# A change to a kernel

A Trainium2 kernel in Tile. Each change is traced through the code before it is run; then its result is given, and at the end why.

## The inputs

From the reference program:

~~~python
D_MODEL = 1024
BATCH = 1
SEQ = 1024
DEPTH = 1
D_MIX = 2 * D_MODEL
ATTN_WIDTH = D_MIX // 2
V_HEAD_DIM = 128
QK_HEAD_DIM = V_HEAD_DIM // 2
ATTN_HEADS = ATTN_WIDTH // V_HEAD_DIM
Q_WIDTH = ATTN_HEADS * 2 * QK_HEAD_DIM
K_WIDTH = ATTN_HEADS * 2 * QK_HEAD_DIM
V_WIDTH = ATTN_HEADS * V_HEAD_DIM
LRU_WIDTH = D_MIX - ATTN_WIDTH
LRU_BLOCKS = 8
LRU_BLOCK = LRU_WIDTH // LRU_BLOCKS
LRU_C = 8.0
CONV_WIDTH = 4
Q_BLOCK = 128
NORM_EPS = 1e-6
IN_SPLITS = (Q_WIDTH, K_WIDTH, V_WIDTH, ATTN_WIDTH, LRU_WIDTH, LRU_WIDTH)
D_IN_PROJ = sum(IN_SPLITS)
SPLIT_POINTS = tuple(int(v) for v in np.cumsum(IN_SPLITS)[:-1])
SSD_D_INNER = 1024
SSD_HEAD_DIM = 64
SSD_HEADS = SSD_D_INNER // SSD_HEAD_DIM
SSD_GROUPS = 2
SSD_STATE = 128
SSD_CONV = 4
SSD_CHUNK = 128
SSD_CONV_DIM = SSD_D_INNER + 2 * SSD_GROUPS * SSD_STATE
ATTN_HEAD_DIM = 128
ATTN_HEADS_PER_GROUP = 4
DILATED_GROUPS = ((128, 1), (512, 4), (2048, 16))
ATTN_WIDTH_2 = ATTN_HEADS_2 * ATTN_HEAD_DIM
EPS = 1e-6
def setup_inputs(seed=0):
    out = dict(first_inputs(seed))
    for name, value in second_inputs(seed + 1).items():
        if name != "x":
            out[name + "_2"] = value
    return out
def setup_inputs(seed=0):
    import zlib
    import numpy as np
    out = dict(_drawn_inputs(seed))
    spreads = {}
    factors = {'lambda_q1': 3.446,
     'lambda_q2': 8.0,
     'b_rgate': 8.0,
     'b_igate': 8.0,
     'b_ada_2': 3.487,
     'conv_b_2': 8.0,
     'd_skip_2': 8.0,
     'ssd_norm_w_2': 5.191,
     'q_norm_w_2': 8.0,
     'k_norm_w_2': 8.0,
     'pool_scale_2': 4.861}
    for name, (base, spread) in spreads.items():
        noise = np.random.default_rng([zlib.crc32(name.encode()), seed]).standard_normal(out[name].shape)
        drawn = base * np.exp(spread * noise) if base else spread * noise
        out[name] = __import__('jax').numpy.asarray(drawn.astype(out[name].dtype))
    for name, factor in factors.items():
        out[name] = (out[name] * factor).astype(out[name].dtype)
    return out
~~~

## The kernel

This version passes the check below. Parts that the changes do not touch are left out, as marked.

~~~python
import math
from contextlib import ExitStack
import numpy as np
import concourse.bass as bass
import concourse.tile as tile
from concourse import mybir
from concourse._compat import with_exitstack
from concourse.masks import make_identity
F32 = mybir.dt.float32
F32R = mybir.dt.float32r
AF = mybir.ActivationFunctionType
ALU = mybir.AluOpType
AX = mybir.AxisListType
P = 128
S = 1024
D = 1024
NT = S // P
# ... lines 18 to 33 left out
def tile_kernel(ctx, tc, A, out):
    nc = tc.nc
    dma = nc.sync.dma_start
    pool = ctx.enter_context(tc.tile_pool(name="sb", bufs=1))
    PS = []
    def psum_pool(name):
        if PS:
            PS.pop().close()
        PS.append(ExitStack())
        return PS[-1].enter_context(tc.tile_pool(name=name, bufs=1, space=bass.MemoryType.PSUM))
    psum = psum_pool("ps")
    dram = ctx.enter_context(tc.tile_pool(name="dr", bufs=1, space=bass.MemoryType.DRAM))
    BUFS = {"H": 16, "W": 16, "ex": 4, "ga": 2}
    def g(tag, name, dt=F32, shape=(P, 1024)):
        return pool.tile(list(shape), dt, name=name, tag=tag, bufs=BUFS[tag])
    def hslot(name, shape=(P, 1024)):
        return g("H", name, F32R, shape)
    def wt(name, dt=F32, shape=(P, 512)):
        return pool.tile(list(shape), dt, name=name, tag="wt", bufs=5)
# ... lines 53 to 57 left out
    def small(name, w=8, tag="sm"):
        if w > 8:
            return pool.tile([P, w], F32, name=name, tag="smx", bufs=2)
        return pool.tile([P, w], F32, name=name, tag=tag, bufs=SB[tag])
    ps_ring = [0, ("mm",)]
    def mm_ps(name):
# ... lines 64 to 69 left out
        return psum.tile([P, 512], F32, name=name, tag="mm", bufs=2)
    def s_ps(name):
        return psum.tile([P, 1024], F32, name=name, tag="s", bufs=2)
    def t_ps(name):
        return psum.tile([P, 512], F32, name=name, tag="t", bufs=2)
    def const(name, w, dt=F32):
        return pool.tile([P, w], dt, name=name, bufs=1)
    def load_w(src, kg, n, name="w"):
        wr = pool.tile([P, kg, n], F32, name=name + "r", tag="wr", bufs=2)
        dma(wr, src)
        wh = pool.tile([P, kg, n], F32R, name=name + "h", tag="wh", bufs=3)
        wl = pool.tile([P, kg, n], F32R, name=name + "l", tag="wl", bufs=3)
        split(wh, wl, wr)
        return wh, wl
    def split(hi, lo, src):
        nc.scalar.activation(hi, src, AF.Copy)
        nc.vector.tensor_tensor(lo, src, hi.bitcast(F32), op=ALU.subtract)
# ... lines 87 to 101 left out
    def stream(items, xh, xl, at=3):
        step, late = 0, []
        for load, hf, post in items:
            wh, wl = load()
# ... lines 106 to 119 left out
        for _, x in late:
# ... lines 121 to 128 left out
    def adv(gen, n):
        for _ in range(n):
            next(gen, None)
    def mm3(pp, sh, sl, mh, ml, first, last):
        nc.tensor.matmul(pp, sh, mh, start=first, stop=False)
        nc.tensor.matmul(pp, sh, ml, start=False, stop=False)
        nc.tensor.matmul(pp, sl, mh, start=False, stop=last)
# ... lines 136 to 140 left out
    ident = const("ident", P)
# ... lines 142 to 149 left out
    for hf in range(2):
        xn = []
        for tt in range(4):
            t = hf * 4 + tt
            xt = g("W", "xt")
# ... lines 155 to 169 left out
    def softplus(dst, z, T):
        e, r, r2, acc = T
# ... lines 172 to 181 left out
        nc.vector.tensor_tensor(acc, acc, r, op=ALU.mult)
        nc.vector.scalar_tensor_tensor(dst, z, 0.0, acc, op0=ALU.max, op1=ALU.add)
# ... lines 184 to 203 left out
    def load_split_H(src, kg, n, tag="H", name="wo"):
        wr = pool.tile([P, kg, n], F32, name=name + "r", tag="wr", bufs=2)
        dma(wr, src)
        wh, wl = g(tag, name + "h", F32R, (P, kg, n)), g(tag, name + "l", F32R, (P, kg, n))
        split(wh, wl, wr)
        return wh, wl
# ... lines 210 to 214 left out
    def ada(j, ta="W", tr="ga"):
        acc = g(ta, "ada")
        for k in range(8):
            wr = g(tr, "adar")
# ... lines 219 to 282 left out
    ps_ring[1] = ("mm", "s")
    for n in range(8):
        if n == 7:
            hd_f, hd_t = diff_heads(0)
            adv(hd_f, 64)
        wh, wl = load_w(A["w1t"][32 + n], 8, P, "wx")
        xl_ = g("ex", "xlru", F32, (P, 1028))
        nc.vector.memset(xl_[:, 0:3], 0.0)
        for hf in range(2):
            pp = proj_T(wh, wl, hh, hl, hf, "plx")
            nc.scalar.activation(xl_[:, 3 + hf * 512:3 + hf * 512 + 512], pp, AF.Copy)
        xc = g("W", "xc")
# ... lines 295 to 302 left out
        for hf in range(2):
# ... lines 304 to 312 left out
        rg, gi = g("W", "rg"), g("W", "gi")
        for q, dst, bias in ((0, rg, "b_r"), (1, gi, "b_i")):
            for hf in range(2):
                c = slice(hf * 512, hf * 512 + 512)
                ws = slice(q * P, q * P + P)
# ... lines 318 to 323 left out
        nc.scalar.activation(th, rg, AF.Tanh, scale=sp8[:, n:n + 1])
        nc.scalar.activation(rg, rg, AF.Exp, scale=nsp8[:, n:n + 1])
# ... lines 326 to 330 left out
        nc.vector.tensor_tensor(gi, gi, xc, op=ALU.mult)
        nc.vector.tensor_tensor(gi, gi, m2, op=ALU.mult)
        hs = g("W", "hs")
        nc.vector.tensor_tensor_scan(hs, rg, gi, 0.0, op0=ALU.mult, op1=ALU.add)
# ... lines 335 to 345 left out
    ps_ring[1] = ("mm",)
# ... lines 347 to 349 left out
    def front(T, i):
# ... lines 351 to 355 left out
        for e in range(2):
# ... lines 357 to 367 left out
            ex = g("ex", "exp")
# ... lines 369 to 378 left out
    def back(T, F, osb, oss, r0):
# ... lines 380 to 392 left out
        def prod(lo, n_, wth, wtl):
            for b in range(0, n_, P):
                vb = vt[lo // 512][:, b // P]
                nc.tensor.matmul(po[:, 0:256], wth[:, b:b + P], vb, start=lo + b == 0, stop=False)
                nc.tensor.matmul(po[:, 0:P], wtl[:, b:b + P], vb[:, 0:P], start=False, stop=lo + b + P == ext)
# ... lines 398 to 407 left out
        t3 = w1("t3")[:, 0:P]
        nc.scalar.activation(t3, oc, AF.Square, scale=r[:, 0:1], accum_out=oss[:, ii:ii + 1])
# ... lines 410 to 417 left out
        pt = t_ps("oT")
# ... lines 419 to 425 left out
    def w_out_lru():
        W, Y = [[], []], {}
        def unit(t, hf):
            c = slice(hf * 512, hf * 512 + 512)
            yh, yl = Y[t]
            pp = mm_ps("pwo")
            for k in range(8):
                wh, wl = W[hf][k // 2]
# ... lines 434 to 441 left out
        for hf in range(2):
            for kp in range(4):
                wr = pool.tile([P, 2, 512], F32, name="wor", tag="wr", bufs=2)
                dma(wr, A["w_out"][8 + 2 * kp:10 + 2 * kp, :, 0, hf * 512:hf * 512 + 512].rearrange("k p f -> p k f"))
                wh, wl = (hslot("woh", (P, 2, 512)) for _ in range(2))
                split(wh, wl, wr)
                W[hf].append((wh, wl))
# ... lines 449 to 451 left out
        for hf in range(2):
            for t in range(3):
                yield from unit(t, hf)
        for t in range(3, NT):
            load_y(t)
            for hf in range(2):
                yield from unit(t, hf)
    NONE = iter(())
    bk, fin = NONE, NONE
    for h in range(8):
        T = hd_t
        if h < 7:
            hd_f, hd_t = diff_heads(h + 1)
        else:
            hd_f = w_out_lru()
        ga = g("ga", "gat")
        dma(ga, ga_dr[h])
        for i in range(8):
            if i % 4 == 0:
                osb = wt("osb")
                acc = (osb, small("oss", 4, "sl"), small("r0", 4, "sl"))
            adv(bk, 1)
            F = front(T, i)
            adv(hd_f, 4)
            adv(bk, 1)
            adv(hd_f, 4)
            adv(bk, 1)
            if i % 4 == 1:
                adv(fin, 2)
            if i % 4 == 0 and h + i:
                fin = finish(*pend)
                adv(fin, 1)
            bk = back(T, F, *acc)
            if i % 4 == 3:
                pend = (h, ga, i // 4, *acc)
    adv(hd_f, 4)
    adv(bk, 1)
    adv(hd_f, 2)
    adv(bk, 1)
    adv(hd_f, 2)
    adv(bk, 1)
    adv(hd_f, 4)
    fin = finish(*pend)
    adv(fin, 1)
    adv(hd_f, 8)
    adv(fin, 1)
    ps_ring[1] = ("mm", "s")
    adv(hd_f, 200)
    def to_hT(xns, t0, dh, dl, s_, b_):
        for kp in range(4):
            pt = t_ps("hT")
            for q in range(2):
                for i in range(2):
                    nc.tensor.transpose(pt[:, q * 256 + i * P:q * 256 + i * P + P],
                                        xns[i][:, (kp * 2 + q) * P:(kp * 2 + q) * P + P], ident)
            for q in range(2):
# ... lines 508 to 510 left out
                nc.scalar.activation(dh[k][:, c], pq, AF.Identity, scale=s_[:, k:k + 1], bias=b_[:, k:k + 1])
# ... lines 512 to 514 left out
    W = [load_split_H(A["w_out"][k], 1, 1024, "W") for k in range(8)]
    pg = g("ga", "pg")
# ... lines 517 to 520 left out
    for t in range(NT):
        yh, yl = load_w(yA_dr[t // 4][:, :, (t % 4) * P:(t % 4) * P + P], 8, P, "y")
        pps = [mm_ps("pwo") for _ in range(2)]
        out_rows(pps, yh, yl, W, 8)
# ... lines 525 to 527 left out
        yp = g("ex", "yp")
        dma(yp, yp_dr[t])
        xt = g("ga", "xt")
        dma(xt, A["x"][t * P:(t + 1) * P, :])
        for hf in range(2):
            c = slice(hf * 512, hf * 512 + 512)
            nc.vector.tensor_tensor(yp[:, c], yp[:, c], pps[hf], op=ALU.add)
        xn = g("ex", "xn")
        ss = small("ss", 1)
        nc.scalar.activation(xn, yp, AF.Square, accum_out=ss)
        rs = rstd_of(ss, D, 1, "n1")
        nc.vector.scalar_tensor_tensor(yp, yp, rs, pg, op0=ALU.mult, op1=ALU.mult)
        nc.vector.tensor_tensor(yp, yp, xt, op=ALU.add)
        dma(x1_dr[t], yp)
        ss2 = small("ss", 1)
        nc.scalar.activation(xn, yp, AF.Square, accum_out=ss2)
        rs2 = rstd_of(ss2, D, 1, "n2")
        nc.vector.tensor_scalar(xn, yp, rs2, None, op0=ALU.mult)
        xns.append(xn)
# ... lines 547 to 549 left out
    s2, b2, g2 = const("s2", 8), const("b2", 8), const("g2", 8)
# ... lines 551 to 554 left out
    hconv = vec[:, o_:o_ + 60]
    nc.vector.tensor_scalar(hconv, hconv, 0.5, None, op0=ALU.mult)
    xs_dr = [dram.tile([P, 8, P], F32, name=f"xs{c}") for c in range(8)]
    zs_dr = [dram.tile([P, 4, 256], F32, name=f"zs{c}") for c in range(8)]
    ys_dr = dram.tile([P, 8, S], F32, name="ys")
    th_dr = [dram.tile([P, S], F32, name=f"th{m}") for m in range(24)]
    g1_dr = dram.tile([P, D], F32, name="g1")
    BC = [g("W", "BC", F32, (P, 4, 256)) for _ in range(4)]
    ada_n = {}
    def xbc(m):
        wh, wl = load_w(A["w2x"][m], 8, P, "wx2")
        xl_ = g("ex", "xlru", F32, (P, 1028))
        nc.vector.memset(xl_[:, 0:3], 0.0)
        for hf in range(2):
            pp = proj_T(wh, wl, h2h, h2l, hf, "px2")
            nc.scalar.activation(xl_[:, 3 + hf * 512:3 + hf * 512 + 512], pp, AF.Copy)
            yield xl_
    first = [xbc(m) for m in (8, 9)]
    for x in first:
        next(x)
    to_hT(*turn)
    for m in (8, 9, 10, 11, 0, 1, 2, 3, 4, 5, 6, 7):
        if m in (8, 9):
            xl_ = next(first[m - 8])
# ... lines 579 to 586 stand in the diff
        th = g("ex", "th2")
        nc.scalar.activation(th, xc, AF.Tanh)
        if m >= 8:
            for q in range(4):
                c = slice(q * 256, q * 256 + 256)
                nc.vector.scalar_tensor_tensor(BC[q][:, m - 8], th[:, c], 1.0, xc[:, c], op0=ALU.add, op1=ALU.mult)
        else:
            nc.vector.scalar_tensor_tensor(xc, th, 1.0, xc, op0=ALU.add, op1=ALU.mult)
            if m in (0, 2, 4, 6):
                j = {0: 3, 2: 4, 4: 5, 6: 2}[m]
                ada_n[j] = ada(j, "W", "W")
            if m in (2, 4, 6):
                j = {2: 3, 4: 4, 6: 5}[m]
                ada_cols(ada_n[j], j, {3: b2, 4: s2, 5: g2}[j])
            for hf in range(2):
                pt = t_ps("xsT")
                for q in range(4):
                    nc.tensor.transpose(pt[:, q * P:q * P + P], xc[:, hf * 512 + q * P:hf * 512 + q * P + P], ident)
                xo = wt("xo")
                nc.scalar.activation(xo, pt, AF.Copy)
# ... lines 607 to 610 left out
    bro = g("ga", "brow")
    dma(bro[0:1], A["b_ada_row"][2048:3072].unsqueeze(0))
    nc.vector.tensor_tensor(ag[0:1], ag[0:1], bro[0:1], op=ALU.add)
    for hf in range(2):
        c = slice(hf * 512, hf * 512 + 512)
        pp = t_ps("pg1")
        nc.tensor.matmul(pp, ones, ag[:, c], start=True, stop=True)
        go = wt("g1o")
        nc.scalar.activation(go, pp, AF.Copy, scale=0.5)
# ... lines 620 to 623 left out
    for zb in range(4):
        if zb == 0:
            wz = []
            for kk in range(4):
                wr = pool.tile([P, 2, 272], F32, name="wz0", tag="wr", bufs=2)
                dma(wr, A["w2z0"][kk])
                tg = "W"
                w0h, w0l = g(tg, "wz0h", F32R, (P, 2, 272)), g(tg, "wz0l", F32R, (P, 2, 272))
                split(w0h, w0l, wr)
                for j in range(2):
                    wz.append((w0h[:, j], w0l[:, j]))
            nn = 272
        else:
            nn = 256
            wz = []
            for kh in range(2):
                a, b = load_w(A["w2z"][zb - 1, kh], 4, 256, "wz")
                for j in range(4):
                    wz.append((a[:, j], b[:, j]))
        for t in range(NT):
            pp = mm_ps("pz")
            tc_ = slice(t * P, t * P + P)
            for k in range(8):
                mm3(pp[:, 0:nn], h2h[k][:, tc_], h2l[k][:, tc_], wz[k][0], wz[k][1], k == 0, k == 7)
            zt, zo = w1("zt"), w1("zo")
            nc.scalar.activation(zt, pp[:, 0:256], AF.Tanh, scale=0.5)
# ... lines 650 to 653 left out
    tmpx = g("ex", "dtt", F32, (P, 8, P))
    softplus(dt, dt, [tmpx[:, i] for i in range(4)])
    Aneg = small("Aneg", 16)
# ... lines 657 to 661 left out
    pa = t_ps("pac")
# ... lines 663 to 669 left out
    pr = t_ps("pacT")
    nc.tensor.transpose(pr[:, 0:P], acum, ident)
    acr = w1("acr")
    nc.vector.tensor_copy(acr[:, 0:P], pr[:, 0:P])
    ac_dr = dram.tile([8, 2, 8, P], F32, name="acT")
# ... lines 675 to 677 left out
    def gate_tile(m):
        wh, wl = load_w(A["w2g"][m], 8, P, "wgt")
        for hf in range(2):
            pp = mm_ps("pgt")
            c = slice(hf * 512, hf * 512 + 512)
            for k in range(KD):
                mm3(pp, wh[:, k], wl[:, k], h2h[k][:, c], h2l[k][:, c], k == 0, k == KD - 1)
            to = gt("gto")
            nc.scalar.activation(to, pp, AF.Tanh, scale=0.5)
            dma(th_dr[m][:, c], to)
    ps_ring[1] = ("mm",)
    st = g("W", "st")
    sth = stl = None
    def ssd_end(c, yv, rs):
# ... lines 692 to 694 left out
        yT = g("ga", "yT", F32, (P, 8, P))
        for kh in range(2):
            pt = t_ps("ysT")
            for k in range(4):
                nc.tensor.transpose(pt[:, k * P:k * P + P], yv[:, (kh * 4 + k) * P:(kh * 4 + k) * P + P], ident)
# ... lines 700 to 702 left out
    end = None
    for c in range(8):
        q, o = c // 2, (c % 2) * P
        xs = g("ex", "xs", F32, (P, 16, 64))
        dma(xs.rearrange("p h e -> p (h e)"), xs_dr[c].rearrange("p a b -> p (a b)"))
        zs = g("ga", "zs")
        dma(zs, zs_dr[c].rearrange("p a b -> p (a b)"))
        ch = slice(c * 16, c * 16 + 16)
        X = g("ex", "X", F32, (P, 16, 64))
        nc.vector.tensor_tensor(X, xs, bc_h(dt[:, ch], 64), op=ALU.mult)
        XHL = [g("W", "XHL", F32R, (P, 8, 2, 64)) for _ in range(2)]
        for gg in range(2):
            hs_ = slice(gg * 8, gg * 8 + 8)
            nc.scalar.activation(XHL[gg][:, :, 0], X[:, hs_], AF.Copy)
# ... lines 717 to 725 left out
        pt = t_ps("pcb")
# ... lines 727 to 738 left out
        for gg in range(2):
# ... lines 740 to 764 left out
            if c < 7:
# ... lines 766 to 770 left out
                else:
                    s3 = st[:, gc].rearrange("p (h e) -> p h e", h=8)
# ... lines 773 to 783 left out
        end = (c, yv, rs)
# ... lines 785 to 791 left out
    def dilated_heads(hd):
# ... lines 793 to 816 left out
        def qk_post(z):
            col = qsc if z == 0 else V("k_norm")
            raws = []
            def post(pp, hf):
# ... lines 821 to 829 left out
                def late():
# ... lines 831 to 838 left out
                    yield
# ... lines 840 to 842 left out
                    nc.vector.scalar_tensor_tensor(sq, raw, col, sq, op0=ALU.mult, op1=ALU.mult)
                    yield
                    split(perm_out(QK[z][0], hf), perm_out(QK[z][1], hf), perm_in(sq))
                return late()
            return post
        def items():
            tc.keep_in_program_order(nc.scalar.preload_act_table_set("natural_log_exp_and_others"))
            for j, post in ((12 + hd, qk_post(0)), (24 + hd, qk_post(1)), (hd, v_post)):
                yield from halves(lambda j=j: load_w(A["w2h"][j], 8, P, "wq2"), post)
        return items, VT, QK
    def merge(j, ot):
        os_ = [ot]
        for i in range(2):
            o_ = g("ex", "og", F32, (P, 8, 130))
            dma(o_, og_dr[i][j].rearrange("(b p) f -> p b f", p=P))
            os_.append(o_)
        ns = [o_[:, :, 128] for o_ in os_]
        ls = [o_[:, :, 129] for o_ in os_]
        mn, den, tm_ = small("mn"), small("den"), small("tmm")
# ... lines 862 to 864 left out
        for i in range(3):
            e_ = small("E")
            E.append(e_)
# ... lines 868 to 879 left out
        yield
        for hf in range(2):
            pt = t_ps("yaT")
            for tt in range(4):
                nc.tensor.transpose(pt[:, tt * P:tt * P + P], ot[:, hf * 4 + tt, 0:P], ident)
            yo = wt("yo")
            nc.scalar.activation(yo, pt, AF.Copy)
# ... lines 887 to 889 left out
    def all_heads():
        for hd in ORDER:
            items, VT, QK = dilated_heads(hd)
            heads[hd] = (VT, QK)
            yield from items()
        yield from u_items()
    us = []
    def u_post(pp, hf):
        if hf == 0:
            us.append(g("W", "u"))
        nc.scalar.activation(us[-1][:, hf * 512:hf * 512 + 512], pp, AF.Copy)
    def u_items():
        for i in range(8):
            yield from halves(lambda i=i: load_w(A["w2u"][i], 8, P, "wu"), u_post)
    psum = psum_pool("psc")
    hd_f = stream(all_heads(), h2h, h2l, 6)
    adv(hd_f, 48)
    def front2(hd, b, s, bias, ot):
        gi = hd // 4
        (qh, ql), (kh, kl) = heads[hd][1]
        two = (gi == 0 and b > 0) or (gi == 1 and b % 2 == 1)
        n_ = 256 if two else P
        kb0 = b - 1 if two else b
# ... lines 913 to 919 left out
        nc.vector.tensor_tensor_reduce(se, se, bias[:, 256 - n_:256], -1.0, -NEG,
                                       op0=ALU.add, op1=ALU.min, accum_out=nm)
        ex = w1("ex2")
        nc.scalar.activation(ex[:, 0:n_], se, AF.Exp, bias=nm, scale=-1.0, accum_out=ot[:, b, 129:130])
        return n_, kb0, ex
    def back2(hd, b, s, ot, F):
        n_, kb0, ex = F
        VT = heads[hd][0]
        pt, po = s[:, 256:256 + n_], s[:, 0:256]
        for kk in range(0, n_, P):
            nc.tensor.transpose(pt[:, kk:kk + P], ex[:, kk:kk + P], ident)
        wth, wtl = w1("wth2", F32R), w1("wtl2", F32R)
        split(wth[:, 0:n_], wtl[:, 0:n_], pt)
        yield
# ... lines 934 to 941 left out
        gi, j = hd // 4, hd % 4
        if gi == 1:
# ... lines 944 to 946 left out
        if gi == 2:
# ... lines 948 to 950 left out
        if gi == 0:
            pend.append((hd, ot))
    pend, flight, mg = [], [], NONE
    for hd in ORDER:
        bias = gt("bias", F32, (P, 256))
        dma(bias, A["bias2"][:, hd])
        ot = g("ex", "ot", F32, (P, 8, 130))
        for b in range(8):
            sb_ = psum.tile([P, 512], F32, name="s2", tag="b", bufs=4)
            flight.append(back2(hd, b, sb_, ot, front2(hd, b, sb_, bias, ot)))
            adv(hd_f, 2)
            if len(flight) > 1:
                adv(flight[-2], 1)
            adv(hd_f, 2)
            if len(flight) > 2:
                adv(flight.pop(0), 1)
            if b == 2 and pend:
                mg = merge(*pend.pop())
                adv(mg, 1)
            if b == 5:
                adv(mg, 1)
# ... lines 972 to 977 stand in the diff
    psum = psum_pool("psd")
    ps_ring[1] = ("mm", "s")
    pool_h, pool_l = [], []
    invc = const("invc", 16)
    dma(invc, A["invc"])
    for gi in range(4):
        w = 2 << gi
        wm = [pool.tile([P, 2, 256], d_, name="wm", tag="wt", bufs=5) for d_ in (F32, F32R, F32R)]
        dma(wm[0], A["w_mix"][gi])
        split(wm[1], wm[2], wm[0])
        pooled = us[gi * 2:gi * 2 + 2]
        for u in pooled:
            pads = [g("ex", "up", F32, (P, 1040)) for _ in range(min(gi + 1, 2))]
            for p_ in pads:
                nc.vector.memset(p_[:, 0:16], 0.0)
            cur = pads[0]
            nc.vector.tensor_copy(cur[:, 16:17], u[:, 0:1])
            nc.vector.tensor_tensor(cur[:, 17:1040], u[:, 1:1024], u[:, 0:1023], op=ALU.add)
            for j in range(1, gi + 1):
                nx = pads[j % 2]
                nc.vector.tensor_tensor(nx[:, 16:1040], cur[:, 16:1040], cur[:, 16 - (1 << j):1040 - (1 << j)], op=ALU.add)
                cur = nx
# ... lines 1000 to 1006 stand in the diff
            tg = "W" if gi < 3 else "H"
            pool_h.append(g(tg, "plh", F32R))
            pool_l.append(g(tg, "pll", F32R))
        for hf in range(2):
            c = slice(hf * 512, hf * 512 + 512)
            ph = []
            for i in range(2):
                a, b = gt("ph", F32R), gt("pl", F32R)
                split(a, b, pooled[i][:, c])
                ph.append((a, b))
            for i in range(2):
                pp = t_ps("pmx")
                ws = slice(i * P, i * P + P)
                for k in range(2):
                    mm3(pp, wm[1][:, k, ws], wm[2][:, k, ws], ph[k][0], ph[k][1], k == 0, k == 1)
                m = gi * 2 + i
                nc.scalar.activation(pool_h[m][:, c], pp, AF.Copy, scale=V("pool_scale", m))
                nc.vector.scalar_tensor_tensor(pool_l[m][:, c], pp, V("pool_scale", m),
                                               pool_h[m][:, c].bitcast(F32), op0=ALU.mult, op1=ALU.subtract)
    def load_res(src, tag):
        wr = pool.tile([P, S], F32, name="resr", tag="wr", bufs=2)
        dma(wr, src)
        a, b = g(tag, "resh", F32R), g(tag, "resl", F32R)
        split(a, b, wr)
# ... lines 1031 to 1037 stand in the diff
        mx = g("ex", "mx")
        if src is not None:
            dma(mx, src)
        for hf in range(2):
            c = slice(hf * 512, hf * 512 + 512)
            if src is None:
                nc.vector.scalar_tensor_tensor(mx[:, c], sg[:, c], 1.0, pps[hf], op0=ALU.add, op1=ALU.mult)
            else:
                nc.vector.scalar_tensor_tensor(sg[:, c], sg[:, c], 1.0, pps[hf], op0=ALU.add, op1=ALU.mult)
                nc.vector.tensor_tensor(mx[:, c], mx[:, c], sg[:, c], op=ALU.add)
        if dst is not None:
            dma(dst, mx)
        return mx
    def proj_res(wk, xh, xl, name):
        pps = []
        for hf in range(2):
            pp = mm_ps(name)
            c = slice(hf * 512, hf * 512 + 512)
            n_ = len(xh)
            for k in range(n_):
                mm3(pp, wk[k][0], wk[k][1], xh[k][:, c], xl[k][:, c], k == 0, k == n_ - 1)
            pps.append(pp)
        return pps
    for m in range(8):
        wh, wl = load_w(A["w_po"][m], 8, P, "wpo")
        pps = proj_res([(wh[:, k], wl[:, k]) for k in range(8)], pool_h, pool_l, "ppo")
        mixing(m, 2, pps, None, mix_dr[m])
        if m == 1:
            ya = [load_res(ya_dr[j], "H") for j in range(4)]
        if m == 3:
            ys = [load_res(ys_dr[:, k], "W" if k % 2 else "H") for k in range(4)]
    for mp in range(4):
        wh, wl = load_w(A["w_ao"][mp], 4, 256, "wao")
        for i in range(2):
            ws = slice(i * P, i * P + P)
            pps = proj_res([(wh[:, k, ws], wl[:, k, ws]) for k in range(4)], [x[0] for x in ya],
# ... lines 1074 to 1088 stand in the diff
        for kp in range(4):
            if kp % 2 == 0:
                s = s_ps("hT")
            pt = s[:, kp % 2 * 512:kp % 2 * 512 + 512]
            for q in range(2):
                for i in range(2):
                    nc.tensor.transpose(pt[:, q * 256 + i * P:q * 256 + i * P + P],
                                        xns[i][:, (kp * 2 + q) * P:(kp * 2 + q) * P + P], ident)
            for q in range(2):
                k = kp * 2 + q
                nc.scalar.activation(raw3[k][:, t0 * P:t0 * P + 256], pt[:, q * 256:q * 256 + 256], AF.Identity,
                                     scale=s2[:, k:k + 1], bias=b2[:, k:k + 1])
    def part(name, k, src, tag):
        x = g(tag, "h3p", F32R, (P, 2, 512))
        split(x[:, 0], x[:, 1], src)
        h3[name, k] = x
    xns, turn = [], None
# ... lines 1106 to 1116 stand in the diff
            to_raw(*turn)
            turn = None
            if t == 4:
# ... lines 1120 to 1126 stand in the diff
            c = slice(hf * 512, hf * 512 + 512)
# ... lines 1128 to 1134 stand in the diff
        rs = rstd_of(ss, D, 1, "n3")
        nc.vector.tensor_scalar(xn, xt, rs, None, op0=ALU.mult)
        xns.append(xn)
# ... lines 1138 to 1144 stand in the diff
            ra, rb = (g("ga", "wf", F32, (P, 2, 512)) for _ in range(2))
        else:
            ra, rb = (pool.tile([P, 2, 512], F32, name="wf", tag="wr", bufs=2) for _ in range(2))
        dma(ra, A["w_ff1"][n, :, 0:2])
        dma(rb, A["w_ff1"][n, :, 2:4])
        a11, a12, a21, a22 = ra[:, 0], ra[:, 1], rb[:, 0], rb[:, 1]
        cnt = [0]
        def part_w(src):
            tg = ("wh", "wl")[cnt[0] % 2]
            cnt[0] += 1
            x = pool.tile([P, 2, 512], F32R, name="wfp", tag=tg, bufs=3)
            split(x[:, 0], x[:, 1], src)
            return x
        def prod(src, b):
            w = part_w(src)
            bank = mm_ps("pf1")
            for k in range(4):
                ks = slice(k * P, k * P + P)
                x = h3[b, k]
                mm3(bank, w[:, 0, ks], w[:, 1, ks], x[:, 0], x[:, 1], k == 0, k == 3)
            return bank
        tt = nc.vector.tensor_tensor
        o1, o2 = g("ex", "hid1"), g("ex", "hid2")
        c11, c12, c21, c22 = (o[:, i * 512:i * 512 + 512] for o in (o1, o2) for i in range(2))
        def square(o):
            nc.scalar.activation(o, o, AF.Relu)
            nc.scalar.activation(o, o, AF.Square)
        nc.scalar.activation(c12, prod(a11, "b11"), AF.Copy)
        tt(c11, c12, prod(a12, "b21"), op=add)
        square(c11)
        yield
        s3 = gt("s3")
        tt(s3, a11, a21, op=sub)
# ... lines 1178 to 1255 stand in the diff
    A = {}
    def cols(v):
        return np.asarray(v).reshape(-1, P).T
    def tm(w, m0, m1):
        K = w.shape[0]
        w = w[:, m0 * P:m1 * P]
        return np.ascontiguousarray(w.reshape(K // P, P, m1 - m0, P).transpose(2, 1, 0, 3))
    parts = {
        "pre_g": cols(f["pre_norm_g"][0]), "conv_w": cols(f["conv_w"][0]), "conv_b": cols(f["conv_b"][0]),
        "b_r": cols(f["b_rgate"][0]), "b_i": cols(f["b_igate"][0]), "lru_lam": cols(f["lru_lambda"][0]),
        "subln": cols(f["subln_g"][0]),
        "c": cols(f["c_2"][0]), "b_ada": cols(f["b_ada_2"][0]), "n1": cols(f["norm1_w_2"][0]),
        "n2": cols(f["norm2_w_2"][0]), "conv_w2": cols(f["conv_w_2"][0]), "conv_b2": cols(f["conv_b_2"][0]),
        "dt_bias": np.broadcast_to(f["dt_bias_2"][0], (P, 16)), "a_log": np.broadcast_to(f["a_log_2"][0], (P, 16)),
        "d_skip": np.broadcast_to(f["d_skip_2"][0], (P, 16)), "ssd_norm": cols(f["ssd_norm_w_2"][0]),
# ... lines 1271 to 1273 left out
    A["lam4"] = np.broadcast_to(np.concatenate([f[k][0] for k in ("lambda_q1", "lambda_k1", "lambda_q2", "lambda_k2")]),
                                (P, 256))
    vec = np.zeros((P, NVEC), np.float32)
    for n, v in parts.items():
# ... lines 1278 to 1282 left out
    A["w_out"] = np.ascontiguousarray(f["w_out"][0].reshape(16, P, 1, 1024))
# ... lines 1284 to 1286 left out
    A["w_ri"] = np.concatenate([f["w_rgate"][0], f["w_igate"][0]], axis=2)
    A["cmask"] = np.where(np.arange(P)[None, :] <= np.arange(P)[:, None], 0.0, NEG).astype(np.float32)
    w2 = f["w_in_2"][0]
    def tok(w, n, kg):
        return np.ascontiguousarray(w.reshape(8 // kg, kg, P, n).transpose(0, 2, 1, 3))
    A["w2x"] = tm(w2[:, 1024:2560], 0, 12)
    A["w2z0"] = tok(np.concatenate([w2[:, 0:256], w2[:, 2560:2576]], axis=1), 272, 2)
    A["w2z"] = np.stack([tok(w2[:, i * 256:(i + 1) * 256], 256, 4) for i in (1, 2, 3)])
    A["w2h"] = np.concatenate([tm(w2[:, o:o + 1536], 0, 12) for o in (5648, 2576, 4112)])
    A["w2u"] = tm(w2[:, 7184:8208], 0, 8)
    A["w2g"] = tm(w2[:, 8208:11280], 0, 24)
    A["w_mix"] = np.ascontiguousarray(f["w_pool_mix_2"][0].reshape(4, 2, P, 256).transpose(0, 2, 1, 3))
    A["w_po"] = tm(f["w_pool_out_2"][0], 0, 8)
    A["w_so"] = tm(f["w_ssd_out_2"][0], 0, 8)
    A["w_ao"] = np.ascontiguousarray(f["w_attn_out_2"][0].reshape(4, P, 4, 256).transpose(2, 1, 0, 3))
# ... lines 1302 to 1308 stand in the diff
    A["bias2"] = alibi_tables()
    return A
def alibi_tables():
    def pow2(k):
        start = 2.0 ** (-8.0 / k)
        return [start ** (i + 1) for i in range(k)]
    slopes = np.sort(np.asarray(pow2(8) + pow2(16)[0::2][:4], np.float32))[::-1].reshape(3, 4)
    i = np.arange(P)[:, None]
    j = np.arange(256)[None, :]
    rel = i + P - j
    t = np.zeros((P, 12, 256), np.float32)
    for g_, dil in enumerate((1, 4, 16)):
        for h in range(4):
# ... lines 1322 to 1325 left out
            t[:, g_ * 4 + h] = np.where(ok, -slopes[g_, h] * (r * dil).astype(np.float32), np.float32(NEG))
    return t
def kernel(**inputs):
    import concourse.bacc as bacc
    from concourse.bass_utils import run_bass_kernel_spmd
    arrays = {f"in_{n}_dram": np.ascontiguousarray(a) for n, a in pack(inputs).items()}
    nc = bacc.Bacc("TRN2", target_bir_lowering=False, num_devices=1)
    A = {}
    for n, a in arrays.items():
        A[n[3:-5]] = nc.dram_tensor(n, a.shape, mybir.dt.from_np(a.dtype), kind="ExternalInput").ap()
    out = nc.dram_tensor("out_0_dram", (S, D), F32, kind="ExternalOutput").ap()
# ... lines 1337 to 1339 left out
    return r.results[0]["out_0_dram"].reshape(1, S, D)
~~~

## The check

Each version is built for the chip and then run in the instruction-level simulator with its race detector on. The run must end, and the outputs must be finite and agree with the reference within bounds. A version can fail by a data race, a semaphore race, a deadlock, NaN or inf, wrong values, a read of memory that it has not written, or a refusal by the build. The simulator fills memory that was never written with NaN and refuses most reads of bytes that still belong to an earlier tile. Tile gives a tile its slot at its first write; tiles of one tag take their slots in the order in which the code first writes them, while other ready work may be reordered; a deadlock over slots is found when the kernel is built.

## Change 1, to the kernel above

~~~diff
--- before.py
+++ after.py
@@ -579,8 +579,8 @@
         else:
             _, xl_ = xbc(m)
         xc = g("ga", "xc2")
-        nc.vector.tensor_scalar(xc, xl_[:, 3:1027], hconv[:, 36 + m:37 + m], hconv[:, 48 + m:49 + m],
-                                op0=ALU.mult, op1=ALU.add)
+        nc.scalar.activation(xc, xl_[:, 3:1027], AF.Identity, scale=hconv[:, 36 + m:37 + m],
+                             bias=hconv[:, 48 + m:49 + m])
         for j in range(3):
             nc.vector.scalar_tensor_tensor(xc, xl_[:, j:j + 1024], hconv[:, j * 12 + m:j * 12 + m + 1], xc,
                                            op0=ALU.mult, op1=ALU.add)
@@ -972,6 +972,7 @@
             adv(hd_f, 2)
     adv(flight[-1], 1)
     for x in flight:
+        adv(hd_f, 4)
         adv(x, 1)
     mg = merge(*pend.pop())
     adv(mg, 1)
@@ -1000,7 +1001,7 @@
             nc.vector.scalar_tensor_tensor(cur[:, 16:16 + w - 1], cur[:, 16:16 + w - 1], float(w), invc[:, 0:w - 1],
                                            op0=ALU.mult, op1=ALU.mult)
             nc.vector.scalar_tensor_tensor(u, cur[:, 16:1040], 1.0 / w, u, op0=ALU.mult, op1=ALU.subtract)
-        adv(hd_f, 32)
+        adv(hd_f, 24 if gi == 0 else 32)
         if gi == 0:
             adv(mg, 1)
         for _ in range(2):
@@ -1031,7 +1032,7 @@
         return a, b
     mix_dr = [dram.tile([P, S], F32, name=f"mixa{m}") for m in range(8)]
     mixb_dr = [dram.tile([P, S], F32, name=f"mixb{m}") for m in range(8)]
-    mixf_dr = dram.tile([P, 8, S], F32, name="mixf")
+    mixf_dr = dram.tile([P, 6, S], F32, name="mixf")
     def mixing(m, gate, pps, src, dst=None):
         sg = g("ga", "sg")
         dma(sg, th_dr[gate * 8 + m])
@@ -1074,15 +1075,18 @@
                            [x[1] for x in ya], "pao")
             mixing(mp * 2 + i, 1, pps, mix_dr[mp * 2 + i], mixb_dr[mp * 2 + i])
         ys.append(load_res(ys_dr[:, 4 + mp], "W"))
+    mxs = []
     for m in range(8):
         wh, wl = load_w(A["w_so"][m], 8, P, "wso")
         pps = proj_res([(wh[:, k], wl[:, k]) for k in range(8)], [x[0] for x in ys],
                        [x[1] for x in ys], "pso")
-        mx7 = mixing(m, 0, pps, mixb_dr[m], mixf_dr[:, m] if m < 7 else None)
+        mx = mixing(m, 0, pps, mixb_dr[m], mixf_dr[:, m] if m < 6 else None)
+        if m >= 6:
+            mxs.append(mx)
     g1b = g("ga", "g1b")
     dma(g1b, g1_dr)
-    x2_dr = [dram.tile([P, D], F32, name=f"x2_{t}") for t in range(NT)]
-    W2 = [load_split_H(A["w_out2"][k], 1, 1024, "H" if k < 4 else "W") for k in range(8)]
+    x2_dr = dram.tile([P, NT, D], F32, name="x2")
+    W2 = [load_split_H(A["w_out2"][k], 1, 1024, "H" if k < 6 else "W") for k in range(8)]
     raw3 = [g("W", "raw3") for k in range(8)]
     h3 = {}
     def to_raw(xns, t0):
@@ -1106,11 +1110,12 @@
     for t in range(NT):
         tc_ = slice(t * P, t * P + P)
         wr = pool.tile([P, 8, P], F32, name="mxtr", tag="wr", bufs=2)
-        dma(wr[:, 0:7], mixf_dr[:, 0:7, tc_])
+        dma(wr[:, 0:6], mixf_dr[:, 0:6, tc_])
         yh = pool.tile([P, 8, P], F32R, name="mxth", tag="wh", bufs=3)
         yl = pool.tile([P, 8, P], F32R, name="mxtl", tag="wl", bufs=3)
-        split(yh[:, 0:7], yl[:, 0:7], wr[:, 0:7])
-        split(yh[:, 7], yl[:, 7], mx7[:, tc_])
+        split(yh[:, 0:6], yl[:, 0:6], wr[:, 0:6])
+        for m in (6, 7):
+            split(yh[:, m], yl[:, m], mxs[m - 6][:, tc_])
         pps = [mm_ps("pw2") for _ in range(2)]
         out_rows(pps, yh, yl, W2, 8)
         if turn is not None:
@@ -1120,7 +1125,7 @@
                 for k in range(4):
                     part("b11", k, raw3[k][:, 0:512], "H")
                 for k in range(4):
-                    part("b21", k, raw3[4 + k][:, 0:512], "H")
+                    part("b21", k, raw3[4 + k][:, 0:512], "W")
         xt = g("ga", "x1t")
         dma(xt, x1_dr[t])
         for hf in range(2):
@@ -1128,7 +1133,7 @@
             tm_ = wt("tmx")
             nc.vector.tensor_tensor(tm_, pps[hf], g1b[:, c], op=ALU.mult)
             nc.vector.tensor_tensor(xt[:, c], xt[:, c], tm_, op=ALU.add)
-        dma(x2_dr[t], xt)
+        dma(x2_dr[:, t], xt)
         xn = g("ex", "xn")
         ss = small("ss", 1)
         nc.scalar.activation(xn, xt, AF.Square, accum_out=ss)
@@ -1138,7 +1143,8 @@
         if t % 2 == 1:
             turn = (xns, t - 1)
             xns = []
-    hid_dr = [dram.tile([P, S], F32, name=f"hid{n}") for n in range(32)]
+    PARTS = ("b11", "t3", "t2", "t1", "b21", "b22", "t4")
+    hid_dr = [{p: dram.tile([P, 4, 512], F32, name=f"hid{j}{p}") for p in PARTS} for j in range(4)]
     sub, add = ALU.subtract, ALU.add
     def ff1(n):
         if n % 2:
@@ -1178,78 +1184,183 @@
         tt(a21, a21, a22, op=add)
         tt(a11, a21, a11, op=sub)
         tt(c12, c12, prod(a11, "t2"), op=add)
-        tt(c21, c12, prod(s3, "t3"), op=add)
+        yield
         p5 = prod(a21, "t1")
-        tt(c12, c12, p5, op=add)
-        tt(c22, c21, p5, op=add)
+        tt(c22, c12, p5, op=add)
+        yield
+        p7 = prod(s3, "t3")
+        tt(c21, c12, p7, op=add)
+        nc.scalar.activation(c12, c22, AF.Copy)
+        tt(c22, c22, p7, op=add)
         square(c22)
+        yield
         tt(a12, a12, a11, op=sub)
         tt(c12, c12, prod(a12, "b22"), op=add)
         square(c12)
-        dma(hid_dr[2 * n], o1)
+        o3, o4 = g("W", "hid3"), g("W", "hid4")
+        t1, t2, t3, t4 = (o[:, i * 512:i * 512 + 512] for o in (o3, o4) for i in range(2))
+        tt(t1, c12, c11, op=sub)
+        tt(t3, c22, c12, op=sub)
+        tt(t2, c22, t1, op=sub)
         tt(c21, c21, prod(a22, "t4"), op=sub)
         square(c21)
-        dma(hid_dr[2 * n + 1], o2)
+        tt(t4, t2, c21, op=sub)
+        for p, x in zip(PARTS, (c11, t3, t2, t1, c21, c22, t4)):
+            dma(hid_dr[n // 4][p][:, n % 4], x)
         yield
-    ps_ring[1] = ("mm", "t", "s")
     first = [ff1(n) for n in range(2)]
     for x in first:
         next(x)
     to_raw(*turn)
+    ps_ring[1] = ("mm", "t", "s")
     tt = nc.vector.tensor_tensor
+    l_, h_ = slice(0, 512), slice(512, 1024)
     for k in range(4):
         a, b = raw3[k], raw3[4 + k]
-        l_, h_ = slice(0, 512), slice(512, 1024)
         tt(a[:, l_], a[:, h_], a[:, l_], op=sub)
         part("t1", k, a[:, l_], "H")
         tt(a[:, l_], b[:, h_], a[:, l_], op=sub)
-        part("t2", k, a[:, l_], "W")
+        part("t2", k, a[:, l_], "H")
+    adv(first[0], 2)
     for k in range(4):
         a, b = raw3[k], raw3[4 + k]
         tt(a[:, h_], b[:, h_], a[:, h_], op=sub)
         part("t3", k, a[:, h_], "W")
+    adv(first[0], 1)
+    adv(first[1], 1)
+    for k in range(4):
+        a, b = raw3[k], raw3[4 + k]
         part("b22", k, b[:, h_], "H")
         tt(b[:, l_], a[:, l_], b[:, l_], op=sub)
     for k in range(4):
         part("t4", k, raw3[4 + k][:, l_], "W")
     for n in range(16):
         x = first[n] if n < 2 else ff1(n)
-        adv(x, 2)
-    ps_ring[1] = ("mm", "s")
-    facc = [g("W", "facc") for _ in range(8)]
-    def fa(m, hf):
-        return facc[m][:, hf * 512:hf * 512 + 512]
-    for j in range(8):
-        hd = []
+        adv(x, 6)
+    psum = psum_pool("psf")
+    acc = {}
+    def two(tag, name, dt=F32):
+        if tag in BUFS:
+            return [g(tag, name, dt, (P, 2, 512)) for _ in range(2)]
+        return [pool.tile([P, 2, 512], dt, name=name, tag=tag, bufs={"wr": 2, "wh": 3, "wl": 3}[tag]) for _ in range(2)]
+    def parts(src):
+        r = []
+        for h in range(2):
+            r.append([pool.tile([P, 2, 512], F32R, name="wfp", tag=t_, bufs=3) for t_ in ("wh", "wl")])
+            split(*r[h], src[h])
+        return r
+    def hid_parts(j, p):
+        r = []
+        for h in range(2):
+            hr = g("ex", "hidr", F32, (P, 2, 512))
+            dma(hr, hid_dr[j][p][:, 2 * h:2 * h + 2])
+            r.append([g("H", "hidp", F32R, (P, 2, 512)) for _ in range(2)])
+            split(*r[h], hr)
+        return r
+    def products(j):
+        a11, a12, a21, a22 = (two(t_, "wf2") for t_ in ("ga", "wr", "W", "W"))
+        for x, m, k in ((a11, 0, 0), (a12, 0, 1), (a21, 1, 0), (a22, 1, 1)):
+            for h in range(2):
+                dma(x[h], A["w_ff2"][j, m, k, :, 2 * h:2 * h + 2])
+        def each(d, x, y, op):
+            for h in range(2):
+                tt(d[h], x[h], y[h], op=op)
+        yield "b11", parts(a11), hid_parts(j, "b11")
+        each(a11, a11, a21, sub)
+        yield "t3", parts(a11), hid_parts(j, "t3")
+        each(a11, a22, a11, sub)
+        yield "t2", parts(a11), hid_parts(j, "t2")
+        each(a21, a21, a22, add)
+        yield "t1", parts(a21), hid_parts(j, "t1")
+        yield "b21", parts(a12), hid_parts(j, "b21")
+        each(a12, a12, a11, sub)
+        yield "b22", parts(a12), hid_parts(j, "b22")
+        yield "t4", parts(a22), hid_parts(j, "t4")
+    def residual(m0, hf):
+        x = [g("H", "x2t", F32, (P, 4, 2, P)) for _ in range(2)]
+        for i in range(2):
+            m = (m0 + 2 * i) * P
+            dma(x[i].rearrange("p q a f -> p q (a f)"), x2_dr[:, hf * 4:hf * 4 + 4, m:m + 2 * P])
+        return [x[i // 2][:, :, i % 2] for i in range(4)]
+    def store(c, m0, hf):
         for i in range(4):
-            hr = g("ex", "hidr")
-            dma(hr, hid_dr[j * 4 + i])
-            a, b = g("H", "hdh", F32R), g("H", "hdl", F32R)
-            split(a, b, hr)
-            hd.append((a, b))
-        for mp in range(4):
-            wh, wl = load_w(A["w_ff2"][j, mp], 4, 256, "wf2")
-            for i in range(2):
-                m = mp * 2 + i
-                ws = slice(i * P, i * P + P)
-                pps = proj_res([(wh[:, k, ws], wl[:, k, ws]) for k in range(4)], [x[0] for x in hd],
-                               [x[1] for x in hd], "pf2")
-                for hf in range(2):
-                    if j == 0:
-                        nc.scalar.activation(fa(m, hf), pps[hf], AF.Copy)
-                    else:
-                        nc.vector.tensor_tensor(fa(m, hf), fa(m, hf), pps[hf], op=ALU.add)
-                    if j == 7:
-                        nc.vector.tensor_scalar(fa(m, hf), fa(m, hf), g2[:, m:m + 1], None, op0=ALU.mult)
-                        x2t = wt("x2t")
-                        for q in range(4):
-                            dma(x2t[:, q * P:q * P + P], x2_dr[hf * 4 + q][:, m * P:m * P + P])
-                        pt = t_ps("fT")
-                        for q in range(4):
-                            nc.tensor.transpose(pt[:, q * P:q * P + P], fa(m, hf)[:, q * P:q * P + P], ident)
-                        nc.vector.tensor_tensor(x2t, x2t, pt, op=ALU.add)
-                        dma(out[hf * 512:hf * 512 + 512, m * P:m * P + P].rearrange("(q p) f -> p q f", p=P),
-                            x2t.rearrange("p (q f) -> p q f", q=4))
+            m, x = m0 + i, x2[m0, hf][i]
+            pt = psum.tile([P, 2, 512], F32, name="fT", tag="q", bufs=4)[:, 0]
+            for q in range(4):
+                nc.tensor.transpose(pt[:, q * P:q * P + P], c[i][:, q * P:q * P + P], ident)
+            tt(x, x, pt.rearrange("p (q f) -> p q f", q=4), op=add)
+            dma(out[hf * 512:hf * 512 + 512, m * P:m * P + P].rearrange("(q p) f -> p q f", p=P), x)
+            yield
+    def merge4(d, x, y, op):
+        for i in range(4):
+            tt(d[i], x[i], y[i], op=op)
+    def scaled(d, m0):
+        for i in range(4):
+            nc.scalar.activation(d[i], d[i], AF.Copy, scale=g2[:, m0 + i:m0 + i + 1])
+    def scaled_sum(d, x, col, m0):
+        for i in range(4):
+            nc.vector.scalar_tensor_tensor(d[i], x[i], col[:, m0 + i:m0 + i + 1], d[i], op0=ALU.mult, op1=add)
+    ng2 = small("ng2")
+    nc.vector.tensor_scalar(ng2, g2, -1.0, None, op0=ALU.mult)
+    todo = [(j, p) for j in range(4) for p in PARTS]
+    gens = [products(j) for j in range(4)]
+    ahead = next(gens[0])
+    stores, x2 = [], {}
+    def flush():
+        for _ in stores.pop(0):
+            pass
+    for n, (j, p) in enumerate(todo):
+        _, w, x = ahead
+        if n + 1 < len(todo):
+            ahead = next(gens[todo[n + 1][0]])
+        qs = [psum.tile([P, 2, 512], F32, name="q", tag="q", bufs=4) for _ in range(2)]
+        end = n + 1 == len(todo)
+        for k, m in [(k, m) for m in range(4) for k in range(4)] if end else [(k, m) for k in range(4) for m in range(4)]:
+            ks = slice(m * P, m * P + P)
+            mm3(qs[m // 2][:, m % 2], w[k // 2][0][:, k % 2, ks], w[k // 2][1][:, k % 2, ks],
+                x[k // 2][0][:, k % 2], x[k // 2][1][:, k % 2], k == 0, k == 3)
+            if end and (m, k) in ((0, 3), (2, 3)):
+                flush()
+        if j == 0:
+            acc[p] = [wt("acc") for _ in range(4)] if p == "t4" else [t_[:, h] for t_ in two("W", "acc") for h in range(2)]
+        ps = [qs[m // 2][:, m % 2] for m in range(4)]
+        A_ = acc[p]
+        if j == 0:
+            for m in range(4):
+                nc.scalar.activation(A_[m], ps[m], AF.Copy)
+            continue
+        if j < 3 or p in ("b11", "t3", "t2", "t1"):
+            merge4(A_, A_, ps, add)
+        if j < 3:
+            continue
+        if p == "b11":
+            for c in ((4, 1), (0, 0), (0, 1), (4, 0)):
+                x2[c] = residual(*c)
+            merge4(acc["b21"], acc["b21"], A_, add)
+            scaled(acc["b21"], 0)
+        elif p == "t2":
+            merge4(A_, A_, acc["b11"], add)
+        elif p == "t1":
+            merge4(acc["t3"], acc["t3"], acc["t2"], add)
+            merge4(acc["b22"], acc["b22"], acc["t2"], add)
+        elif p == "b21":
+            scaled_sum(A_, ps, g2, 0)
+            stores.append(store(A_, 0, 0))
+            merge4(acc["b22"], acc["b22"], acc["t1"], add)
+            scaled(acc["b22"], 0)
+            merge4(acc["t4"], acc["t3"], acc["t4"], sub)
+            scaled(acc["t4"], 4)
+        elif p == "b22":
+            flush()
+            scaled_sum(A_, ps, g2, 0)
+            stores.append(store(A_, 0, 1))
+            merge4(acc["t1"], acc["t1"], acc["t3"], add)
+            scaled(acc["t1"], 4)
+            stores.append(store(acc["t1"], 4, 1))
+        elif p == "t4":
+            scaled_sum(A_, ps, ng2, 4)
+            stores.append(store(A_, 4, 0))
+    flush()
     PS.pop().close()
 def pack(inp):
     f = {k: np.asarray(v) for k, v in inp.items()}
@@ -1302,7 +1413,7 @@
     A["w_out2"] = np.ascontiguousarray(f["w_out_2"][0].reshape(8, P, 1, 1024))
     A["w_ff1"] = np.ascontiguousarray(f["w_ff1_2"][0].reshape(2, 4, P, 16, 2, P).transpose(3, 2, 4, 0, 1, 5)
                                       .reshape(16, P, 4, 512))
-    A["w_ff2"] = np.ascontiguousarray(f["w_ff2_2"][0].reshape(8, 4, P, 4, 256).transpose(0, 3, 2, 1, 4))
+    A["w_ff2"] = np.ascontiguousarray(f["w_ff2_2"][0].reshape(4, 4, 2, P, 2, 512).transpose(0, 4, 2, 3, 1, 5))
     A["b_ada_row"] = f["b_ada_2"][0]
     A["cst"] = np.triu(np.ones((P, P), np.float32))
     A["invc"] = np.broadcast_to((1.0 / np.arange(1, 17, dtype=np.float32)).astype(np.float32), (P, 16))
~~~

### Trace

1. Hunks in order.
- a. `xc` is first written by a ScalarE `activation` Identity with pointer scale and bias from `hconv`.
- b. `adv(hd_f, 4)` inside the last `flight` loop; `24 if gi == 0 else 32` afterwards.
- c. `mixf_dr` shrinks to 6 rows; `mxs` keeps two "ex" tiles.
- d. `x2_dr` becomes one DRAM tile; `W2` uses "H" for k < 6; `b21` parts move to "W", `t2` parts to "H".
- e. `ff1` is reordered with more yields, takes `o3, o4` from "W" and stores seven parts in `hid_dr`.
- f. ff2 is rewritten as seven products per j, with PSUM pool "psf", tag "q", bufs 4; tags "ga", "wr", "W", "H", "ex", "wh", "wl", "wt".
- g. New packing of `w_ff2`.

2. Hunk a. `activation` computes in*scale+bias, which equals the old mult/add. The `[P,1]` slices of `hconv` are fp32 SBUF, written earlier by `tensor_scalar(hconv, hconv, 0.5, ...)`. Both are legal pointer operands.

3. Hunk b. `flight` holds two generators at the loop's end, so 2×4 = 8 steps move forward and 8+24 = 32. By the time `us[gi*2:gi*2+2]` is read, `hd_f` has advanced at least as far as before. The stream now runs before the last `back2` steps; the body of `stream` is left out, so its slot use cannot be counted.

4. "ex" (4 slots) in the `t` loop. `mxs[0]` and `mxs[1]` live to t=7. `xn` at t=0 and t=1 fill the other two slots. At t=2, `to_raw(*turn)` reads them before the new `xn` is written. At t=7 the `mxs` splits free two slots. `first[0]` takes `o1` only (`o2` is not written before the yield), and `first[1]` takes its `o1`: with `xn6` and `xn7` that makes 4. The final `to_raw` frees two, which the two `o2` take.

5. "H" (16). `W2` k<6 takes 12 slots and `b11` takes 4 at t=4, giving 16. Earlier holders `ya` and `ys[0]`, `ys[2]` end with the `pso` matmuls, which do not wait on `W2`. After t=7: b11 4, t1 4, t2 4, b22 4 = 16.

6. "W" (16). `W2` k=6,7 take 4, `raw3` 8 and `b21` 4, giving 16. After t=7, `W2` frees 4, which `t3` takes: 16 again. Can the `t4` parts get slots? `raw3[0..3]` are last read by `tt(b[:, l_], a[:, l_], b[:, l_])`, all four of which come before the `t4` loop, so four slots come free. `raw3[4..7]` free after `part("t4")`. Steady state is b21, t3, t4 = 12, plus `o3, o4` = 14, and the first `o3` is written after the `t4` parts.

7. Yields against `h3`. `adv(first[0], 2)` runs products t2 and t1, after those parts exist. `adv(first[0], 1)` runs t3, after its parts. `adv(first[1], 1)` runs t2. b22 and t4 run in the final loop. A generator has five yields, so `adv(x, 6)` finishes it. `s3` comes from `gt`, which is left out.

8. ff1 values, with P1 to P7 as in Winograd: `c12`=P1+P6=U2; `c22`=U2+P5=U4; `c21`=U2+P7=U3; `c12`←copy of U4; `c22`=U4+P7=U7. Then `c12`+=P3 and `c21`−=P4. The copy reads `c22` before it is overwritten, and Tile orders that. With B11=c11, B12=c12, B21=c21, B22=c22: t1=B12−B11, t3=B22−B12, t2=B22−t1, t4=t2−B21. The zip pairs `PARTS` with (c11, t3, t2, t1, c21, c22, t4), except that name "b22" holds c22 and "b21" holds c21, as required.

9. Layout of `w_ff2`. The output dims (j,i,half,P,m,512) are transposed to (j,m,half,P,i,512). The row is 1024j+256i+128·half+p, and `ff1(n)` with n=4j+i gives hidden rows 256n+128·half+p, at `hid_dr[n//4][p][:, n%4]`. That reads `o1` as `hid_dr[2n]` and `o2` as `hid_dr[2n+1]` from the old code. `w[k//2][0][:, k%2, ks]` and `x[k//2][0][:, k%2]` use the same i=k.

10. `products`. S3=a11−a21; a22−S3=a21+a22−a11=S2; S1=a21+a22; S4=a12−S2. These pair with t3, t2, t1 and b22. Each in-place update of `a11` and `a12` comes after the split that read the old value.

11. Slots in ff2.
- "W": six accumulators × 2 = 12, plus `a21`, `a22` = 16. At the prefetch of j+1, the new `a21` waits on the split at t1(j), and the new `a22` on the split at t4(j); both were traced earlier. At j=0, all six accumulators were first written before that prefetch.
- "wt": 4 of 5 slots.
- "wh" and "wl": 2 tiles per product, 3 slots. The fourth tile waits for current tile h=0, whose readers are the current matmuls; those need only current operands.
- "H": 4+4 while prefetching. At n=21, t3's 4 plus 8 residual tiles make 12, and the next prefetch makes 16 at most, the product tiles freed by matmuls.
- "ga" and "wr": `a11` and `a12` are released at b22(j), before the next DMA needs them.

12. PSUM. Tag "q" is 4 slots × 2 banks = 8 banks. Each `qs[m//2][:, m%2]` is its own bank, so the four interleaved groups do not share a zero region, as the Trainium skill, PSUM — Partial Sum Buffer, requires. At the end trip, qs0 is written at m=0. The flush at (0,3) cycles four `pt` through the free slots, each freed by its `tt` add. qs1 is first written at m=2. The flush at (2,3) has two slots left, and its sources `acc["t1"]` do not depend on qs.

13. Stores queue. b21 appends (0,0). b22 flushes it and appends (0,1) and (4,1). The end trip flushes both, t4 appends (4,0), and the final `flush()` takes it. There are four appends and four pops.

14. Final sums at j=3.
- C11 = g2·(P2 partial+P1) + g2·ps.
- t2=U2; t3=U3.
- b22 = P3 partial+U2+P5, scaled, plus g2·ps, giving C12.
- t4 = g2·(U3−P4 partial) − g2·ps, giving C21.
- t1 = P5+U3, giving C22.
- `(m0,hf)` values match: C12→(0,1), C21→(4,0), C22→(4,1).

15. `residual` takes `x2_dr[:, hf*4:hf*4+4, m:m+256]` into `p q (a f)`. `x[i//2][:, :, i%2]` is column block m0+i, matching `out[..., m*P:m*P+P]`. All eight `x2_dr[:, t]` were written in the `t` loop. `tt(x, x, pt...)` has one PSUM input. `ng2` is a width-8 `small` tile; the `SB` counts are left out.

16. Weighing. No certain fault was found. The slot counts reach the limit exactly in "W" and "H", and there each wait is released by an instruction traced earlier. The riskiest access is the first write of the `t4` parts into a full "W", closed by `tt(b[:, l_], a[:, l_], b[:, l_], op=sub)` coming before it. A slot deadlock through the left-out `stream` or `gt`, or added rounding from the second Winograd level, remains possible. The forecast is a pass.

Verdict before the run: it passes the check (chance of passing: 66 in 100).

### Result

The version passed the check.

## Why change 1 passed

A near version deadlocked:

~~~text
DeadlockException: Deadlock detected!
Tile wf_22885 (needed by I-22887, InstDMACopy from kernel.py::1149) is waiting for a slot of tag 'ga' of pool 'sb' (bufs=2); all of that tag's slots are held by wf_22579, wf_22580.
Tile h3p_22360 (needed by I-22361, InstActivation from kernel.py::85) is waiting for a slot of tag 'W' of pool 'sb' (bufs=16); all of that tag's slots are held by h3p_22185, h3p_22189, h3p_22193, h3p_22197, h3p_22237, h3p_22241, h3p_22245, h3p_22249, hid3_22330, hid3_22355, hid4_22331, hid4_22356, raw3_21284, raw3_21285, raw3_21286, raw3_21287.
[cut]
~~~

From that version to this one (the hunks that bear on the fault; 7 others are left out):

~~~diff
--- before.py
+++ after.py
@@ -1178,12 +1183,14 @@
         tt(s3, a11, a21, op=sub)
         tt(a21, a21, a22, op=add)
-        nc.scalar.activation(c22, prod(a21, "t1"), AF.Copy)
-        yield
         tt(a11, a21, a11, op=sub)
         tt(c12, c12, prod(a11, "t2"), op=add)
         yield
-        tt(c21, c12, prod(s3, "t3"), op=add)
-        tt(c12, c12, c22, op=add)
-        tt(c22, c21, c22, op=add)
+        p5 = prod(a21, "t1")
+        tt(c22, c12, p5, op=add)
+        yield
+        p7 = prod(s3, "t3")
+        tt(c21, c12, p7, op=add)
+        nc.scalar.activation(c12, c22, AF.Copy)
+        tt(c22, c22, p7, op=add)
         square(c22)
         yield
@@ -1196,5 +1203,4 @@
         tt(t3, c22, c12, op=sub)
         tt(t2, c22, t1, op=sub)
-        yield
         tt(c21, c21, prod(a22, "t4"), op=sub)
         square(c21)
@@ -1203,35 +1209,33 @@
             dma(hid_dr[n // 4][p][:, n % 4], x)
         yield
+    first = [ff1(n) for n in range(2)]
+    for x in first:
+        next(x)
+    to_raw(*turn)
     ps_ring[1] = ("mm", "t", "s")
-    first = [ff1(n) for n in range(2)]
-    def step():
-        for x in first:
-            next(x)
-    step()
-    to_raw(*turn)
     tt = nc.vector.tensor_tensor
     l_, h_ = slice(0, 512), slice(512, 1024)
-    lows, tops = raw3[:4], raw3[4:]
-    for k, (a, b) in enumerate(zip(lows, tops)):
+    for k in range(4):
+        a, b = raw3[k], raw3[4 + k]
         tt(a[:, l_], a[:, h_], a[:, l_], op=sub)
         part("t1", k, a[:, l_], "H")
-    step()
-    for k, (a, b) in enumerate(zip(lows, tops)):
         tt(a[:, l_], b[:, h_], a[:, l_], op=sub)
-        part("t2", k, a[:, l_], "W")
-    step()
-    for k, (a, b) in enumerate(zip(lows, tops)):
+        part("t2", k, a[:, l_], "H")
+    adv(first[0], 2)
+    for k in range(4):
+        a, b = raw3[k], raw3[4 + k]
         tt(a[:, h_], b[:, h_], a[:, h_], op=sub)
         part("t3", k, a[:, h_], "W")
-    step()
-    for k, (a, b) in enumerate(zip(lows, tops)):
+    adv(first[0], 1)
+    adv(first[1], 1)
+    for k in range(4):
+        a, b = raw3[k], raw3[4 + k]
         part("b22", k, b[:, h_], "H")
         tt(b[:, l_], a[:, l_], b[:, l_], op=sub)
-    step()
-    for k, b in enumerate(tops):
-        part("t4", k, b[:, l_], "W")
-    step()
-    for n in range(2, 16):
-        adv(ff1(n), 6)
+    for k in range(4):
+        part("t4", k, raw3[4 + k][:, l_], "W")
+    for n in range(16):
+        x = first[n] if n < 2 else ff1(n)
+        adv(x, 6)
     psum = psum_pool("psf")
     acc = {}
~~~

The tightest place is tag "W" (16 slots) between the end of the `t` loop and the `t4` parts. The message of the near version shows it full: eight `h3p` tiles (the `t2` and `t3` parts there, both "W"), two `hid3`, two `hid4` and four `raw3`, which makes 16. There the `step()` before the `t4` loop ran both `ff1` generators through `o3, o4 = g("W", "hid3"), g("W", "hid4")`, so these took the four slots that `raw3[0..3]` had freed. The waiting `h3p_22360` is the first `t4` part: its number follows `hid4_22356`, and the `t4` parts are the only "W" parts that the code writes after the `hid` tiles. The four `raw3` are released only by the `t4` splits; the `hid` tiles and the `t2` and `t3` parts stay until later work that needs `prod(a22, "t4")` or follows it. The "ga" wait likely follows from that stall.

The rule comes from Tile's slot handling and the code: a slot is taken at first write, within one tag in code order, and freed after the last access. In this version the last advances before the `t4` loop are `adv(first[0], 1)` and `adv(first[1], 1)`, which stop short of `o3, o4`. "W" holds `b21` 4, `t3` 4, `raw3` 8 = 16; `tt(b[:, l_], a[:, l_], b[:, l_], op=sub)` frees four, the `t4` parts take them, and their splits free `raw3[4..7]` for the `hid` tiles. This version was not run on a chip.

The trace in hindsight. Step 6 decided it: it counted "W" to 16, found the four slots freed for the `t4` parts, and noted that `o3` is first written after them, which is the order the near version broke. Step 5 is false in one detail: the `ya` tiles are last read by the `pao` matmuls, not the `pso` ones, so they are freed earlier and the count of "H" stands. Steps 3, 7 and 15 left `stream`, `gt` and `SB` uncounted. The pass settles, for the build and the simulator, the doubts about a slot deadlock through those lines and about added rounding.

To carry over. When generator steps are interleaved with the filling of a pool tag that is already at its `bufs` limit, list the holders at each first write in code order, and check that the slot needed is freed by an instruction that does not itself depend on the waiting tile.
